# A change to a kernel

A Trainium2 kernel in raw Bass. Each change is traced through the code before it is run; then its result is given, and at the end why.

## The inputs

From the reference program:

~~~python
D_MODEL = 1024
BATCH = 1
SEQ = 128
DEPTH = 1
DEC_BATCH = 1
DEC_SEQ = 1024
PAST_LEN = 256
GRID_W = 64
CONV_W = D_MODEL // 2
DN_HEADS = 4
DK = 128
DV = 128
QK_W = DN_HEADS * DK
V_W = DN_HEADS * DV
D_MIX = CONV_W + V_W
D_FF = ((8 * D_MODEL // 3 + 127) // 128) * 128
CHUNK = 64
EPS = 1e-6
IN_COLS = 3 * CONV_W + 2 * QK_W + 2 * V_W + 4 * DN_HEADS
kernel_name = "hybrid_conv_gdn_diffusion_step"
_drawn_inputs = setup_inputs
def setup_inputs(seed: int = 0) -> dict:
    key = jax.random.key(seed)
    ks = jax.random.split(key, 24)
    nrm = lambda k, shape, s: jax.random.normal(k, shape, jnp.float32) * s
    dt = jnp.exp(jax.random.uniform(ks[10], (DEPTH, 2, DN_HEADS), jnp.float32,
                                    np.log(1e-3), np.log(1e-1)))
    return {
        "x_prompt": nrm(ks[0], (BATCH, SEQ, D_MODEL), 1.0),
        "x_sample": nrm(ks[1], (DEC_BATCH, DEC_SEQ, D_MODEL), 1.0),
        "state_deltanet": nrm(ks[2], (DEC_BATCH, DEPTH, 2, DN_HEADS, DK, DV), 0.3),
        "c": nrm(ks[3], (DEC_BATCH, D_MODEL), 1.0),
        "c_ctx": nrm(ks[4], (D_MODEL,), 1.0),
        "w_ada": nrm(ks[5], (DEPTH, D_MODEL, 6 * D_MODEL), 0.5 * D_MODEL ** -0.5),
        "b_ada": nrm(ks[6], (DEPTH, 6 * D_MODEL), 0.02),
        "norm1_w": 1.0 + nrm(ks[7], (DEPTH, D_MODEL), 0.02),
        "w_in": nrm(ks[8], (DEPTH, D_MODEL, IN_COLS), D_MODEL ** -0.5),
        "conv_a_w": nrm(ks[9], (DEPTH, 3, CONV_W), 0.5),
        "qkv_conv_w": nrm(ks[11], (DEPTH, 3, 2 * QK_W + V_W), 0.5),
        "a_log": jnp.log(jax.random.uniform(ks[12], (DEPTH, 2, DN_HEADS), jnp.float32, 1.0, 16.0)),
        "dt_bias": dt + jnp.log(-jnp.expm1(-dt)),
        "o_norm_w": 1.0 + nrm(ks[13], (DEPTH, DV), 0.02),
        "w_out": nrm(ks[14], (DEPTH, D_MIX, D_MODEL), D_MIX ** -0.5),
        "norm2_w": 1.0 + nrm(ks[15], (DEPTH, D_MODEL), 0.02),
        "w_up": nrm(ks[16], (DEPTH, D_MODEL, 2 * D_FF), D_MODEL ** -0.5),
        "ffn_conv_w": nrm(ks[17], (DEPTH, 3, 3, D_FF), 1.0 / 3.0),
        "w_down": nrm(ks[18], (DEPTH, D_FF, D_MODEL), D_FF ** -0.5),
        "final_norm_w": 1.0 + nrm(ks[19], (D_MODEL,), 0.02),
    }
def setup_inputs(seed=0):
    import zlib
    import numpy as np
    out = dict(_drawn_inputs(seed))
    spreads = {}
    factors = {'state_deltanet': 2.838, 'o_norm_w': 22.394, 'norm2_w': 8.0, 'final_norm_w': 8.153}
    for name, (base, spread) in spreads.items():
        noise = np.random.default_rng([zlib.crc32(name.encode()), seed]).standard_normal(out[name].shape)
        drawn = base * np.exp(spread * noise) if base else spread * noise
        out[name] = __import__('jax').numpy.asarray(drawn.astype(out[name].dtype))
    for name, factor in factors.items():
        out[name] = (out[name] * factor).astype(out[name].dtype)
    return out
~~~

## The kernel

This version passes the check below. Parts that the changes do not touch are left out, as marked.

~~~python
import numpy as np
import concourse.bass as bass
from concourse import mybir
from concourse.alu_op_type import AluOpType as ALU
F32 = mybir.dt.float32
F32R = mybir.dt.float32r
I32 = mybir.dt.int32
ACT = mybir.ActivationFunctionType
P = 128
D = 1024
KT = D // P
LAT, CTX = 1024, 128
T = LAT + CTX
TW = 384
NT = T // TW
# ... lines 16 to 23 left out
C_BADA, C_N1, C_N2, C_NF, C_CA, C_QK, C_ON, C_C, C_CC, C_FFN = 0, 48, 56, 64, 72, 84, 120, 121, 129, 137
# ... lines 25 to 28 left out
MATS = ["ident", "ones", "UI", "LI", "US", "LS", "CB0", "CB1", "E0", "E1", "I0", "I1", "D32", "OU", "OL"]
C_SUB = C_MAT + len(MATS) * P
Q = 32
N_CONST = C_SUB + 3 * Q
# ... lines 33 to 38 left out
GROUPS = 5
# ... lines 40 to 43 left out
U_FFN = U_OUT + N_OUT
U_TAIL = U_FFN + 1 + 12 * GROUPS
N_SPLIT = U_TAIL + 5
B_FFN = U_FFN
B_TAIL = B_FFN + 1 + 16 * GROUPS
B_NORM = 16
N_UNITS = N_ADA + N_SPLIT
def constants():
    p, f = np.meshgrid(np.arange(P), np.arange(P), indexing="ij")
    same = (p // CH) == (f // CH)
    m = {"ident": p == f, "ones": p >= 0, "UI": same & (p <= f), "LI": same & (p >= f),
# ... lines 55 to 84 left out
def build(nc, const, preds, xT, s0, wts, y_out, s_out, yc_d, g_d):
# ... lines 86 to 88 left out
    def place(name, shape, dt, off=None):
        n = 4
        for s in shape[1:]:
            n *= s
        if off is None:
            off = at[0]
            at[0] += (n + 31) // 32 * 32
        return nc.alloc_sbuf_tensor_at(name, shape, dt, offset=off)
    cst = place("cst", [P, N_CONST], F32)
    prd = place("prd", [P, 2 * len(LEVELS), Q], I32)
    mod = place("mod", [P, 48, 2], F32)
    sc1 = place("sc1", [P, KT, 2], F32)
    sc2 = place("sc2", [P, KT, 2], F32)
    scT = place("scT", [P, KT, 2], F32)
# ... lines 103 to 110 left out
    def blk(n):
        return R0 + n * BLK
    assert blk(35) < 229344
    hH = place("hH", [P, KT, T], F32R, blk(0))
    hL = place("hL", [P, KT, T], F32R, blk(8))
    X = place("X", [P, KT, T], F32, blk(16))
    QKV = place("QKV", [P, 12, T], F32, blk(16))
    sq = place("sq", [P, 2, T], F32, blk(28))
    rstd = place("rstd", [P, T], F32, blk(30))
    ub = place("ub", [P, 2, T], F32, blk(31))
    ss = place("ss", [P, T], F32, blk(15))
# ... lines 122 to 148 left out
    dl = []
# ... lines 150 to 158 left out
    for d in range(2):
# ... lines 160 to 163 left out
        for nm in ("Sa", "Sb"):
            b[nm] = tail_place(f"{nm}{d}", [P, H, P])
        b["QE"], b["Xf"], b["vb"] = b["kbg"], b["A"], b["R1"]
        for nm in ("T", "Tt", "X"):
# ... lines 168 to 170 left out
        dl.append(b)
# ... lines 172 to 174 left out
    pH = place("pH", [P, 4, T], F32R, blk(24))
    pL = place("pL", [P, 4, T], F32R, blk(28))
    GS = (ROWS + 2) * (GRID + 2)
    G = place("G", [P, GS + ZC], F32, blk(32))
    fa = place("fa", [P, 2, T], F32, blk(32) + ((GS + ZC) * 4 + 31) // 32 * 32)
    sq2 = place("sq2", [P, 2, T], F32, blk(24))
    rstd2 = place("rstd2", [P, T], F32, blk(26))
    ub2 = place("ub2", [P, 2, T], F32, blk(27))
    ss2 = place("ss2", [P, T], F32, blk(29))
# ... lines 184 to 190 stand in the diff
        return cst[:, k:k + P]
    def pred(level, upper):
        return prd[:, 2 * level + upper, :]
    def bank3(side, n):
# ... lines 195 to 206 stand in the diff
        dot[0] += 1
        o = dots[0:1, dot[0]:dot[0] + 1]
        if eng is nc.gpsimd:
            nc.gpsimd.tensor_tensor(o, biases[0:1, 0:1], biases[0:1, 0:1], ALU.add)
        else:
            nc.vector.memset(o, 0.0)
    def units(eng, lo, hi, body):
        n = (hi - lo) // 4
        if n > 1:
# ... lines 216 to 240 left out
    with nc.Block() as block:
        @block.sync
        def _(sp):
            sp.dma_start(cst[:], const).then_inc(s["cst_in"], 16)
            def load(w, w4, i):
                sp.dma_start(raw[:, w4 % RAW, :], wts[w]).then_inc(raw_in[w4 % RAW], 16)
            for w in range(RAW):
                load(w, w, 0)
            sp.dma_start(X[:, 0:4, :], xT[:, 0:4, :]).then_inc(s["x_in"], 16)
            def after_ada(w, w4, i):
                sp.wait_ge(s["ada_used"], w - RAW + 1)
                load(w, w4, i)
            def after_split(w, w4, i):
                sp.wait_ge(s["wl_ready"], w - RAW - N_ADA + 1)
                load(w, w4, i)
            units(sp, RAW, N_ADA + RAW, after_ada)
            ahead = N_ADA + U_OUT + 2 + RAW
            units(sp, N_ADA + RAW, ahead, after_split)
            for d in range(2):
                sp.wait_ge(SEM["dve", False], (TT_ - 1) * N_STEP["dve", False] + STEP["dve", "cp", d])
            sp.dma_start(og[:], g_d).then_inc(s["gt_in"], 16)
            sp.dma_start(X[:], xT).then_inc(s["x2_in"], 16)
            sp.wait_ge(SEM["dve", True], TT_ * N_STEP["dve", True])
            for d in range(2):
                sp.dma_start(s_out[:, d, :, :], dl[d]["Sa"][:]).then_inc(s[f"st_out{d}"], 16)
# ... lines 266 to 275 stand in the diff
                    scan = name.isupper()
                    if scan not in parts:
                        continue
                    t = tile if scan else (tile[0], tile[1] + 1)
                    for d in range(2):
                        def after(e, of, dd, back=0):
                            if isinstance(t[0], int) and t[1] < back:
                                return
                            n = N_STEP[e, of.isupper()]
                            eng.wait_ge(SEM[e, of.isupper()], t[0] * n + ((t[1] - back) * n + STEP[e, of, dd]))
                        stage(name, d, t, after).then_inc(SEM[me, scan], 1)
            run((0, -1), (False,))
            if ahead_of_scan:
                ahead_of_scan()
            run((0, 0), (False, True))
            with eng.Fori(1, TT_ - 2) as i:
                run((i, 0), (False, True))
            run((0, TT_ - 2), (False, True))
            if between:
                between()
            run((0, TT_ - 1), (True,))
# ... lines 297 to 303 left out
        def cols_of(t, d, lo, n):
            x = place_of(t, d)
            return slice(x * P + lo, x * P + lo + n) if isinstance(x, int) else bass.ds(x * P + lo, n)
        def at_of(x):
            return slice(x, x + 1) if isinstance(x, int) else bass.ds(x, 1)
# ... lines 309 to 321 left out
        def mask4(m):
            return mat(m).rearrange("p (b n) -> p b n", n=Q).unsqueeze(1).broadcast_to([P, H, P // Q, Q])
        def rows(k, d):
            c = k if d == 0 else 1 - k
            return c, slice(CH * c, CH * c + CH)
        GG, NG, GE, BG, BT, KE, CD0, CD1 = range(0, 32, 4)
        def delta_pool(pool):
            gp = nc.gpsimd
            def stage(name, d, t, after):
                b = dl[d]
# ... lines 332 to 336 left out
                if name == "CD":
                    after("dve", "SU1", d, 1)
                    plain(pool)
                    return gp.tensor_copy(b["cd"][:].unsqueeze(1), SC[:, at_of(place_of(t, d)), d, CD0:CD0 + 8])
                if name == "qd":
                    after("act", "eg", d)
                    after("dve", "cp", d)
                    after("pe", "O1", d, 1)
                    return gp.tensor_tensor(b["QD"][:], b["QE"][:], b["qkv"][:, 0:H, :], ALU.mult)
# ... lines 346 to 354 stand in the diff
            act.wait_ge(side_free[(N_Z - 1) % 2], (N_Z - 1) // 2 + 1)
            def stage(name, d, t, after):
                b = dl[d]
                sc = b["sc"]
                P0, P1 = 4 * d, 4 * d + 1
                if name == "eg":
                    after("pe", "gb", d)
                    after("pe", "wT", d, 1)
                    return A(b["QE"][:], heads(P0), ACT.Exp)
# ... lines 364 to 369 left out
                if name == "nc":
                    after("dve", "a", d)
                    after("pe", "y3", d, 1)
                    for q in range(0, P, Q):
                        last = A(b["X"][q:q + Q], b["A"][q:q + Q, :, q:q + Q], ACT.Copy)
# ... lines 375 to 390 left out
                if name[:2] == "xc":
                    after("pe", "x" + name[2:], d)
                    return A(b["X"][:], small(P1), ACT.Copy, scale=-1.0)
# ... lines 394 to 400 left out
            delta_run(act, "act", stage)
        def delta_dve(dve):
            V = nc.vector
            dve.wait_ge(s["prd_in"], 16)
            def stage(name, d, t, after):
                b = dl[d]
# ... lines 407 to 413 left out
                if name == "g1":
                    after("act", "eg", d)
                    after("pe", "u", d, 1)
                    return V.tensor_tensor(b["R1"][:], heads(P0), bh(mat(f"E{d}")), ALU.add)
                if name == "g2":
                    after("dve", "pt", d, 1)
                    return V.tensor_tensor(b["R2"][:], heads(P0), bh(mat(f"I{d}")), ALU.add)
# ... lines 421 to 424 left out
                    return V.tensor_tensor(b["A"][:], heads(P1), b["R1"][:], ALU.mult)
# ... lines 426 to 430 left out
                if name == "at32":
                    after("pe", "trA", d)
                    after("pe", "x3", d, 1)
                    return V.tensor_tensor(b["AT32"][:], heads(P1), bh(mat("D32")), ALU.mult)
                if name == "t0":
# ... lines 436 to 439 left out
                    return V.tensor_tensor(b["T"][:], b["X"][:], bh(cst[:, k:k + Q]), ALU.mult)
                if name == "t1":
                    after("dve", "t0", d)
                    return V.tensor_tensor(b["T"][:], b["T"][:], bh(cst[:, C_SUB:C_SUB + Q]), ALU.add)
# ... lines 444 to 485 left out
                cur, new = (b["Sa"], b["Sb"]) if k == 0 else (b["Sb"], b["Sa"])
# ... lines 487 to 506 left out
            def ahead_of_scan():
                dve.wait_ge(s["gate_out"], 16 * N_GATE)
                V.memset(oT[:], 0.0).then_inc(s["oz"], 1)
                dve.wait_ge(s["oz"], 2)
            def between():
# ... lines 512 to 514 left out
                V.memset(dl[0]["Sa"][:], 0.0)
                V.memset(dl[1]["Sa"][:], 0.0).then_inc(s["oz"], 1)
            delta_run(dve, "dve", stage, ahead_of_scan, between)
        def delta_pe(pe):
            M = nc.tensor.matmul
            def stage(name, d, t, after):
                b = dl[d]
                P0, P1, S0, S1 = range(4 * d, 4 * d + 4)
                def four(k, left, right, rows=slice(0, P)):
                    for h in range(H):
                        last = M(ps[:, k, h * P:h * P + P], left[rows, h, :],
                                 right[rows, h, :], start=True, stop=True)
                    return last
                def four_small(k, left, right):
                    for h in range(H):
                        last = M(ps[:, k, h * P:h * P + P], left[:, h, :], right.rearrange("p h n -> p (h n)"),
                                 start=True, stop=True)
                    return last
                def turn(k, x, h0=0):
                    for h in range(H):
                        last = nc.tensor.transpose(ps[:, k, h * P:h * P + P], x[:, h0 + h, :], mat("ident"))
                    return last
                q, k_ = b["qkv"][:, 0:H, :], b["qkv"][:, H:2 * H, :]
                if name == "gb":
                    after("pool", "sc", d)
                    after("act", "uc", d, 1)
                    for h in range(H):
                        last = nc.tensor.transpose(ps[:, P0, h * P:h * P + P],
                                                   b["sc"][:, GG + h:GG + h + 1].broadcast_to([P, P]), mat("ident"))
# ... lines 544 to 573 left out
                if name[0] == "y":
# ... lines 575 to 577 left out
                    return four_small(P1, b["TT"], b["X"])
# ... lines 579 to 587 left out
                cur = b["Sa"] if k == 0 else b["Sb"]
                if name[:2] == "WS":
                    after("act", "wc", d)
                    if k == 0:
                        after("dve", "SU1", d, 1)
                        if isinstance(t[0], int) and t[1] == 0:
                            pe.wait_ge(s[f"s0_in{d}"], 16)
# ... lines 595 to 608 left out
                for h in range(H):
                    last = M(ps[:, S0, h * P + c * CH:h * P + c * CH + CH], cur[:, h, :],
                             b["QD"][:, h, c * CH:c * CH + CH], start=(k == 0 and h == 0), stop=False)
                for h in range(H if k else 0):
                    last = M(ps[:, S0, h * P:h * P + P], b["vnew"][:, h, :], b["PT"][:, h, :],
                             start=False, stop=(h == H - 1))
                return last
            delta_run(pe, "pe", stage)
        @block.gpsimd
        def _(pool):
            pool.dma_start(X[:, 4:8, :], xT[:, 4:8, :]).then_inc(s["x_in1"], 16)
# ... lines 620 to 636 left out
            for g in range(N_GATE):
                w = U_GATE + g
                low(w + 2, w + 2)
                pool.wait_ge(side_free[w % 2], w // 2 + 1)
# ... lines 641 to 652 left out
            def p_low(f, slot, cnt):
                pool.wait_ge(s["pH_ready"], cnt)
                nc.gpsimd.tensor_tensor(pL[:, slot, :], fa[:, f % 2, :], pH[:, slot, :].bitcast(F32),
                                        ALU.subtract).then_inc(s["pL_ready"], 1)
# ... lines 657 to 671 left out
        def _(act):
# ... lines 673 to 675 left out
            for k, col in enumerate((C_C, C_CC)):
                last = A(scT[:, :, k], cst[:, col:col + KT], ACT.Tanh, scale=0.5)
            last.then_inc(s["act_step"], 1)
# ... lines 679 to 682 left out
                for j in range(2):
                    last = A(modrow[:, m % 2, 512 * j:512 * j + 512], ps[0:2, 4 + 2 * (m % 2) + j, :], ACT.Copy)
                last.then_inc(s["modrow_ready"], 1)
            astep = Tally(s["act_step"])
            astep.n = 1
            def square(k, b, sqb, total):
                if k == 0:
                    act.wait_ge(s["x_in"] if b < 4 else s["x_in1"], 16)
                else:
# ... lines 692 to 702 stand in the diff
                A(rs[:], rs[:], ACT.Exp, scale=-0.5).then_inc(s["rstd_ready"], 1)
            def norm_high(k, ubuf, shift):
                act.wait_ge(s["mod_ready"], 2)
                for b in range(KT):
                    act.wait_ge(s["u_ready"], 8 * k + b + 1)
                    A(hH[:, b, 0:LAT], ubuf[:, b % 2, 0:LAT], ACT.Identity, bias=mod[:, shift * 8 + b, 0:1])
                    A(hH[:, b, LAT:T], ubuf[:, b % 2, LAT:T], ACT.Identity,
                      bias=mod[:, shift * 8 + b, 1:2]).then_inc(s["hH_ready"], 1)
            for b in range(KT):
                square(0, b, sq, ss)
            ada_rows(0)
            ada_rows(1)
            norm_rstd(0, rstd, 0)
# ... lines 716 to 723 left out
            def evac_rows(side, dst_s, dst_c, row):
                per = TW // GRID
                for n in range(NT):
                    rows = min(per, ROWS - n * per)
                    A(dst_s[:, row + n * per:row + n * per + rows, 1:GRID + 1],
                      bank3(side, n)[:, 0:rows * GRID].rearrange("p (r c) -> p r c", c=GRID), ACT.Copy)
                return A(dst_c[:, 1:CTX + 1], bank3(side, NT - 1)[:, LAT - (NT - 1) * TW:TW], ACT.Copy)
# ... lines 731 to 733 left out
            def qkv_block(b, b4, i):
                act.wait_ge(s["blk_done"], b + 1)
# ... lines 736 to 738 left out
                evac_rows(b4 % 2, zs, zc, 0).then_inc(side_free[b4 % 2], 1)
# ... lines 740 to 748 left out
            def norm_qk(n):
# ... lines 750 to 752 left out
                A(qn[:], QKV[:, n, :], ACT.Square).then_inc(s["qs_ready"], 1)
                for j in range(NT):
                    act.wait_ge(s["qs_done"], NT * n + (j + 1 if j < 1 else NT))
                    A(qn[:, j * TW:j * TW + TW], ps[:, 6 + (NT * n + j) % 2, 0:TW], ACT.Ln,
                      bias=biases[:, 0:1]).then_inc(s["qs_read"], 1)
                act.wait_ge(s["qs_read"], NT * n + NT)
                A(qn[:], qn[:], ACT.Exp, scale=-0.5, bias=(biases[:, 1:2] if n < H else 0.0)).then_inc(s["qr_ready"], 1)
            b = N_QKV
            act.wait_ge(s["blk_done"], b + 1)
            high(b + 2, b + 2, 0)
            for n in range(NT):
                last = A(abT[:, n * TW:n * TW + TW], bank3(b % 2, n)[0:16], ACT.Copy)
            last.then_inc(side_free[b % 2], 1)
            for j in range(4):
                for k in range(3):
                    b = U_CONV + 3 * j + k
                    act.wait_ge(s["blk_done"], b + 1)
                    high(b + 2, b + 2, 0)
                    if k == 0:
                        if j:
                            act.wait_ge(s["yc_out1"], 16 * j)
                        for n in range(NT):
                            last = A(ccb[:, n * TW:n * TW + TW], bank3(b % 2, n), ACT.Copy)
                        last.then_inc(side_free[b % 2], 1)
                    if k == 2:
                        act.wait_ge(side_free[b % 2], b // 2 + 1)
# ... lines 779 to 784 left out
            def table_exps():
# ... lines 786 to 793 left out
                A(cst[:, C_ALOG:C_ALOG + 8], cst[:, C_ALOG:C_ALOG + 8], ACT.Exp).then_inc(s["g_act"], 1)
# ... lines 795 to 808 left out
            for g in range(N_GATE):
                b = U_GATE + g
                act.wait_ge(s["blk_done"], b + 1)
# ... lines 812 to 815 left out
                if g:
                    act.wait_ge(side_free[(b - 1) % 2], (b - 1) // 2 + 1)
                for n in range(NT):
                    last = A(tb[:, n * TW:n * TW + TW], bank3(b % 2, n), ACT.Tanh, scale=0.5)
# ... lines 820 to 826 left out
            for h in range(H):
                A(osq[:, h, :], oT[:, h, :], ACT.Square).then_inc(s["o_sq"], 1)
            for h in range(H):
                act.wait_ge(s["o_st"], h + 1)
                for n in range(NT):
                    last = A(ors[:, h, n * TW:n * TW + TW], bank3(h % 2, n), ACT.Ln, scale=1.0 / P,
                             bias=biases[:, 0:1])
                last.then_inc(s["o_ln"], 1)
            for h in range(H):
                act.wait_ge(s["o_ln"], h + 1)
                A(ors[:, h, :], ors[:, h, :], ACT.Exp, scale=-0.5).then_inc(s["o_rs"], 1)
            for h in range(H):
                act.wait_ge(s["o_m"], h + 1)
                A(hH[:, 4 + h, :], oT[:, h, :], ACT.Copy).then_inc(s["mixH"], 1)
            for b in range(U_OUT, U_FFN):
# ... lines 842 to 848 stand in the diff
            act.wait_ge(s["ffn_init"], 1)
            def gt_block(f, side):
                if not isinstance(f, int) or f:
                    act.wait_ge(s["fc_done"], f)
                evac_rows(side, gs, gc, 1).then_inc(side_free[side], 1)
            def gelu(f, f4):
                act.wait_ge(s["fc_done"], f + 1)
                A(fa[:, f4 % 2, :], fa[:, f4 % 2, :], ACT.Gelu_apprx_tanh).then_inc(s["gelu_done"], 1)
            def p_high(f, f4, slot, side, nfree):
                act.wait_ge(side_free[side], nfree)
                A(pH[:, slot, :], fa[:, f4 % 2, :], ACT.Copy).then_inc(s["pH_ready"], 1)
            act.wait_ge(s["blk_done"], B_FFN + 1)
            high(U_FFN + 2, U_FFN + 2, 0)
            gt_block(0, B_FFN % 2)
            with act.Fori(0, GROUPS) as g:
                ub0, b0 = U_FFN + 1, B_FFN + 1
                for f in range(4):
                    act.wait_ge(s["blk_done"], g * 16 + (b0 + 2 * f + 1))
# ... lines 867 to 869 left out
                    act.wait_ge(s["blk_done"], g * 16 + (b0 + 2 * f + 2))
                    high(g * 12 + (ub0 + 2 * f + 3), ub0 + 2 * f + 3, g * 3)
                    p_high(g * 4 + f, f, f, (b0 + 2 * f + 1) % 2, g * 8 + ((b0 + 2 * f + 1) // 2 + 1))
                for j in range(4):
                    act.wait_ge(s["blk_done"], g * 16 + (b0 + 8 + 2 * j + 2))
                    high(g * 12 + (ub0 + 8 + j + 2), ub0 + 8 + j + 2, g * 3)
            f0 = 4 * GROUPS
            act.wait_ge(s["blk_done"], B_TAIL + 1)
            high(U_TAIL + 2, U_TAIL + 2, 0)
            gelu(f0, f0)
            gt_block(f0 + 1, B_TAIL % 2)
            act.wait_ge(s["blk_done"], B_TAIL + 2)
            high(U_TAIL + 3, U_TAIL + 3, 0)
            p_high(f0, f0, 0, (B_TAIL + 1) % 2, (B_TAIL + 1) // 2 + 1)
            gelu(f0 + 1, f0 + 1)
            act.wait_ge(s["blk_done"], B_TAIL + 3)
            high(U_TAIL + 4, U_TAIL + 4, 0)
# ... lines 887 to 893 stand in the diff
            V.memset(biases[:, 0:1], EPS)
            V.memset(biases[:, 1:2], -0.5 * float(np.log(P)))
            V.memset(biases[:, 2:3], 1.0).then_inc(s["bias_set"], 1)
            dve.wait_ge(s["cst_in"], 16)
            V.tensor_scalar(wqk[:], cst[:, C_QK:C_QK + 36], 0.5, None, ALU.mult)
            V.tensor_scalar(onw[:], cst[:, C_ON:C_ON + 1], 0.5, None, ALU.mult).then_inc(s["oz"], 1)
            dve.wait_ge(s["act_step"], 1)
            dve.wait_ge(s["oz"], 1)
            for k, col in enumerate((C_C, C_CC)):
                last = V.scalar_tensor_tensor(scT[:, :, k], scT[:, :, k], 1.0, cst[:, col:col + KT], ALU.add, ALU.mult)
# ... lines 904 to 906 left out
            def add_bias(lo, hi, n):
                dve.wait_ge(s["modps_ready"], hi)
                V.tensor_tensor(mod[:, 8 * lo:8 * hi, :],
                                ps[:, 3, 16 * lo:16 * hi].rearrange("p (b k) -> p b k", k=2),
                                cst[:, C_BADA + 8 * lo:C_BADA + 8 * hi].unsqueeze(2).broadcast_to([P, 8 * (hi - lo), 2]),
                                ALU.add).then_inc(s["mod_ready"], 1)
                dve.wait_ge(s["mod_ready"], n)
            def scale_of(dst, row, col):
                V.scalar_tensor_tensor(dst[:], mod[:, 8 * row:8 * row + 8, :], 1.0,
                                       cst[:, col:col + 8].unsqueeze(2).broadcast_to([P, 8, 2]),
                                       ALU.add, ALU.mult).then_inc(s["mod_ready"], 1)
            def norm_apply(k, scl, ubuf, rs, shift):
                dve.wait_ge(s["rstd_ready"], k + 1)
                def u_of(b):
                    if b >= 2:
                        dve.wait_ge(s["hL_ready"], 8 * k + b - 1)
                    for which, (lo, hi) in enumerate(((0, LAT), (LAT, T))):
                        last = V.scalar_tensor_tensor(ubuf[:, b % 2, lo:hi], X[:, b, lo:hi], scl[:, b, which:which + 1],
                                                      rs[:, lo:hi], ALU.mult, ALU.mult)
                    last.then_inc(s["u_ready"], 1)
                u_of(0)
                for b in range(KT):
                    if b + 1 < KT:
                        u_of(b + 1)
                    dve.wait_ge(s["hH_ready"], 8 * k + b + 1)
                    dve.wait_ge(s["u_ready"], 8 * k + b + 1)
                    for which, (lo, hi) in enumerate(((0, LAT), (LAT, T))):
                        last = V.scalar_tensor_tensor(hL[:, b, lo:hi], ubuf[:, b % 2, lo:hi],
                                                      mod[:, shift * 8 + b, which:which + 1],
# ... lines 936 to 946 stand in the diff
            dve.wait_ge(s["mod_ready"], 2)
            norm_apply(0, sc1, ub, rstd, 0)
            add_bias(2, 6, 3)
            scale_of(sc2, 4, C_N2)
            dve.wait_ge(s["hL_ready"], 8)
            V.memset(zp[:], 0.0).then_inc(s["z_init"], 1)
            zs = zp[:, 0:ZS].rearrange("p (r c) -> p r c", c=GRID + 2)
            zc = zp[:, ZS:ZS + ZC]
            step = Tally(s["dve_step"])
# ... lines 956 to 967 left out
            def qkv_block(b, b4, chain):
                dve.wait_ge(side_free[b4 % 2], b4 // 2 + 1 if isinstance(b, int) else chain.i * 2 + b4 // 2 + 1)
# ... lines 970 to 978 left out
            chain = Tally(s["conv_step"])
# ... lines 980 to 991 left out
            for j in range(4):
# ... lines 993 to 995 left out
                dve.wait_ge(side_free[b % 2], b // 2 + 1)
                b += 1
                dve.wait_ge(s["blk_done"], b + 1)
                dve.wait_ge(s["conv_done"], N_QKV + j)
                per = TW // GRID
                for n in range(NT):
                    rows = min(per, ROWS - n * per)
                    V.tensor_tensor(zs[:, n * per:n * per + rows, 1:GRID + 1],
                                    bank3(b % 2, n)[:, 0:rows * GRID].rearrange("p (r c) -> p r c", c=GRID),
                                    ccb[:, n * TW:n * TW + rows * GRID].rearrange("p (r c) -> p r c", c=GRID), ALU.mult)
                V.tensor_tensor(zc[:, 1:CTX + 1], bank3(b % 2, NT - 1)[:, TW - CTX:TW], ccb[:, LAT:T],
                                ALU.mult).then_inc(side_free[b % 2], 1)
                dve.wait_ge(side_free[b % 2], b // 2 + 1)
                dve.wait_ge(s["qkv_done"], N_QKV)
                if j:
                    dve.wait_ge(side_free[(b - 2) % 2], (b - 2) // 2 + 1)
                norm_qk(b)
                conv3(chain, lambda t: cst[:, C_CA + 4 * t + j:C_CA + 4 * t + j + 1], s["conv_done"])
                b += 1
                dve.wait_ge(s["blk_done"], b + 1)
                dve.wait_ge(s["conv_done"], N_QKV + j + 1)
                for n in range(NT):
                    last = V.tensor_tensor(ccb[:, n * TW:n * TW + TW], bank3(b % 2, n), acc[:, n * TW:n * TW + TW],
                                           ALU.mult)
                last.then_inc(side_free[b % 2], 1)
# ... lines 1021 to 1024 left out
            def table_alpha():
                ab = ps[:, 6, 0:TT_ * 16].rearrange("p (t c) -> p t c", c=16)
                dve.wait_ge(s["g_act"], 1)
                b8 = lambda col: cst[:, col:col + 8].unsqueeze(1).broadcast_to([P, TT_, 8])
# ... lines 1029 to 1044 left out
            for g in range(N_GATE):
# ... lines 1046 to 1049 left out
                else:
                    dve.wait_ge(side_free[(b - 1) % 2], (b - 1) // 2 + 1)
                for n in range(NT):
                    last = V.scalar_tensor_tensor(acc[:, n * TW:n * TW + TW], tb[:, n * TW:n * TW + TW], 1.0,
                                                  bank3(b % 2, n), ALU.add, ALU.mult)
                last.then_inc(side_free[b % 2], 1)
# ... lines 1056 to 1062 left out
            for h in range(H):
                dve.wait_ge(s["o_rs"], h + 1)
                step.inc(V.tensor_tensor(oT[:, h, :], oT[:, h, :], ors[:, h, :], ALU.mult))
                dve.wait_ge(s["dve_step"], step.value())
                V.scalar_tensor_tensor(oT[:, h, :], oT[:, h, :], onw[:, 0:1], og[:, h, :], ALU.mult,
                                       ALU.mult).then_inc(s["o_m"], 1)
            def residual(b, side, ob, gate):
                xs = (lambda lo, hi: X[:, ob, lo:hi])
                for n in range(NT):
                    lo, hi = n * TW, min((n + 1) * TW, LAT)
                    last = V.scalar_tensor_tensor(xs(lo, hi), bank3(side, n)[:, 0:hi - lo], mod[:, gate * 8 + ob, 0:1],
                                                  xs(lo, hi), ALU.mult, ALU.add)
                last = V.scalar_tensor_tensor(xs(LAT, T), bank3(side, NT - 1)[:, TW - CTX:TW],
                                              mod[:, gate * 8 + ob, 1:2], xs(LAT, T), ALU.mult, ALU.add)
                last.then_inc(side_free[side], 1)
# ... lines 1078 to 1088 stand in the diff
            V.memset(G[:], 0.0).then_inc(s["ffn_init"], 1)
            gs = G[:, 0:GS].rearrange("p (r c) -> p r c", c=GRID + 2)
            gc = G[:, GS:GS + ZC]
            fch = Tally(s["dve_step"])
            fch.n = step.n
            def conv9(f, f4, side, nfree):
                dve.wait_ge(side_free[side], nfree)
                dst = fa[:, f4 % 2, 0:LAT].rearrange("p (r c) -> p r c", c=GRID)
                dctx = fa[:, f4 % 2, LAT:T]
                w = (lambda t: cst[:, C_FFN + FB * t + f:C_FFN + FB * t + f + 1]) if isinstance(f, int) else \
                    (lambda t: cst[:, bass.ds(f + (C_FFN + FB * t), 1)])
                first = True
                for dy in range(3):
                    for dx in range(3):
# ... lines 1103 to 1114 left out
                        else:
                            fch.inc(last)
                            dve.wait_ge(s["dve_step"], fch.value())
            def product(f, f4, side, ndone):
                dve.wait_ge(s["gelu_done"], f + 1)
                dve.wait_ge(s["blk_done"], ndone)
                for n in range(NT):
                    last = V.tensor_tensor(fa[:, f4 % 2, n * TW:n * TW + TW], fa[:, f4 % 2, n * TW:n * TW + TW],
                                           bank3(side, n), ALU.mult)
                last.then_inc(side_free[side], 1)
            conv9(0, 0, B_FFN % 2, B_FFN // 2 + 1)
            def group(g, dyn):
                b0 = B_FFN + 1
                for f in range(4):
                    fi = g * 4 + f
                    bg = b0 + 2 * f
                    if dyn or f:
                        dve.wait_ge(s["pL_ready"], g * 4 + f)
                    conv9(g * 4 + (f + 1), f + 1, bg % 2, g * 8 + (bg // 2 + 1))
                    product(fi, f, (bg + 1) % 2, g * 16 + (bg + 2))
                for ob in range(KT):
                    b = b0 + 8 + ob
                    dve.wait_ge(s["blk_done"], g * 16 + (b + 1))
                    residual(b, b % 2, ob, 5)
            group(0, False)
            with dve.Fori(1, GROUPS) as g:
                fch.enter(g - 1, 32)
                group(g, True)
                fch.leave(GROUPS - 1)
            f0 = 4 * GROUPS
            dve.wait_ge(s["pL_ready"], f0)
            conv9(f0 + 1, f0 + 1, B_TAIL % 2, B_TAIL // 2 + 1)
            product(f0, f0, (B_TAIL + 1) % 2, B_TAIL + 2)
# ... lines 1148 to 1164 stand in the diff
            M = nc.tensor.matmul
            def ada(m):
                for kt in range(KT):
                    u = 8 * m + kt
                    pe.wait_ge(raw_in[u % RAW], (u // RAW + 1) * 16)
                    for j in range(2):
                        last = M(ps[0:2, 4 + 2 * (m % 2) + j, :], scT[:, kt, :], raw[:, u % RAW, 512 * j:512 * j + 512],
                                 start=(kt == 0), stop=(kt == KT - 1))
                    last.then_inc(s["ada_used"], 1)
            def turn(m):
                pe.wait_ge(s["modrow_ready"], m + 1)
                for b in range(KT):
# ... lines 1177 to 1193 stand in the diff
                    turn(m - 1)
            turn(5)
            pe.wait_ge(s["mod_ready"], 3)
            def product_step(side, k, kts, left, right):
                rh, rl = right(k)
                for w, lo in ((wH, False), (wL, True)):
                    lhs = left(w, k)
                    for n in range(NT):
                        c = slice(n * TW, n * TW + TW)
                        last = M(bank3(side, n), lhs, rh[:, c], start=(k == 0 and not lo),
                                 stop=(lo and k == kts - 1))
                        if not lo:
                            M(bank3(side, n), lhs, rl[:, c], start=False, stop=False)
                return last
            def product_block(side, kts, left, right, ready):
                for k in range(kts):
                    ready(k)
                    last = product_step(side, k, kts, left, right)
                last.then_inc(s["blk_done"], 1)
# ... lines 1213 to 1216 left out
            def model_block(u, u4, free, ready):
                pe.wait_ge(s["wl_ready"], u + 1)
                if free[1] is not None:
                    pe.wait_ge(side_free[free[0]], free[1])
                product_block(free[0], KT, w_of(u4), h_of, ready)
            def model_pair(u, b, ready):
                for k in range(KT):
                    ready(k)
                    for o in range(2):
                        if k == 0:
                            pe.wait_ge(s["wl_ready"], u + o + 1)
                            if b + o >= 2:
                                pe.wait_ge(side_free[(b + o) % 2], (b + o) // 2)
                        last = product_step((b + o) % 2, k, KT, w_of(u + o), h_of)
                        if k == KT - 1:
                            last.then_inc(s["blk_done"], 1)
            no_wait = lambda k: None
            h1_ready = lambda k: pe.wait_ge(s["hL_ready"], k + 1)
# ... lines 1235 to 1239 left out
            def norm_qk(k, n, base):
# ... lines 1241 to 1243 left out
                m = NT * n + j
                if j == 0:
                    pe.wait_ge(s["qs_ready"], base + (n + 1))
                if n or j == 2 or not isinstance(base, int):
                    pe.wait_ge(s["qs_read"], base * NT + (m - 1))
                M(ps[:, 6 + m % 2, 0:TW], mat("ones"), qn[:, j * TW:j * TW + TW], start=True,
# ... lines 1250 to 1255 left out
            def table_turn():
                pe.wait_ge(side_free[N_QKV % 2], N_QKV // 2 + 1)
                pe.wait_ge(s["qs_read"], 2 * H * NT)
                for t in range(TT_):
                    last = M(ps[:, 6, 16 * t:16 * t + 16], abT[:, t * P:t * P + P], mat("ident")[0:16, 0:16],
                             start=True, stop=True)
                last.then_inc(s["abt_ready"], 1)
            def table_sums():
                pe.wait_ge(s["g_dve"], 4)
                for d in range(2):
                    for k, m in enumerate((("UI", "LS"), ("LI", "US"))[d]):
                        M(ps[:, 7, 72 * k:72 * k + 72].rearrange("p (t c) -> p t c", c=8)[:, :, 4 * d:4 * d + 4],
                          mat(m), la[:, :, 4 * d:4 * d + 4], start=True, stop=True)
                for k in range(2):
                    last = M(ps[:, 7, 144 + 72 * k:216 + 72 * k], mat(f"CB{k}"), la[:].rearrange("p t c -> p (t c)"),
# ... lines 1271 to 1277 left out
            for h in range(H):
# ... lines 1279 to 1281 left out
                for n in range(NT):
                    last = M(bank3(h % 2, n), mat("ones"), osq[:, h, n * TW:n * TW + TW], start=True, stop=True)
                last.then_inc(s["o_st"], 1)
            pe.wait_ge(s["o_ln"], H)
            def mix_ready(k):
                if k < 4:
                    pe.wait_ge(s[f"yH_in{k // 2}"], 16)
                    pe.wait_ge(s[f"yL_in{k // 2}"], 16)
                else:
                    pe.wait_ge(s["mixL"], k - 3)
# ... lines 1292 to 1299 stand in the diff
                return pH[:, k, :], pL[:, k, :]
            def down(u, u4, b, bdyn, fis, width, p0, first):
                left = lambda o: lambda w, k: w[:, u4 % 2, (k * width + o) * P:(k * width + o) * P + P]
                pe.wait_ge(s["wl_ready"], u + 1)
                if first:
                    pe.wait_ge(s["pL_ready"], p0 + (fis - 1))
                    for o in range(2):
                        pe.wait_ge(side_free[(b + o) % 2], bdyn + (b + o) // 2)
                        for k in range(fis - 1):
                            product_step((b + o) % 2, k, fis, left(o), p_of)
                    pe.wait_ge(s["pL_ready"], p0 + fis)
                    for o in range(2):
                        product_step((b + o) % 2, fis - 1, fis, left(o), p_of).then_inc(s["blk_done"], 1)
                for o in range(2 if first else 0, width):
                    pe.wait_ge(side_free[(b + o) % 2], bdyn + (b + o) // 2)
                    product_block((b + o) % 2, fis, left(o), p_of, no_wait)
            with pe.Fori(0, GROUPS) as g:
                for k in range(1, 8):
                    u, b = U_FFN + 1 + k, B_FFN + 1 + k
                    model_block(g * 12 + u, u, (b % 2, g * 8 + b // 2), no_wait)
                for j in range(4):
                    u, b = U_FFN + 9 + j, B_FFN + 9 + 2 * j
                    down(g * 12 + u, u, b, g * 8, 4, 2, g * 4, j == 0)
                u, b = U_FFN + 13, B_FFN + 17
                model_block(g * 12 + u, u, (b % 2, g * 8 + b // 2), no_wait)
            for k in range(1, 3):
# ... lines 1326 to 1333 stand in the diff
    from concourse.bass_utils import run_bass_kernel_spmd
    f = lambda a: np.asarray(a, dtype=np.float32)
    cols = lambda a: f(a).reshape(-1, P).T
    mats, preds, ind = constants()
    rep = lambda a: np.broadcast_to(f(a).reshape(1, -1), (P, 2 * H))
    const = np.ascontiguousarray(np.concatenate([
        cols(b_ada), cols(norm1_w), cols(norm2_w), cols(final_norm_w), cols(conv_a_w), cols(qkv_conv_w),
        cols(o_norm_w), cols(c), cols(c_ctx), cols(ffn_conv_w), rep(dt_bias), rep(a_log), ind, mats], 1))
    assert const.shape[1] == N_CONST
    tok = np.concatenate([f(x_sample)[0], f(x_prompt)[0]], 0)
    xT = np.ascontiguousarray(tok.T.reshape(KT, P, T).transpose(1, 0, 2))
    s0 = np.ascontiguousarray(f(state_deltanet)[0, 0].transpose(2, 0, 1, 3))
# ... lines 1346 to 1350 left out
    us = [wa[k * P:k * P + P, m * D:m * D + D] for m in range(6) for k in range(KT)]
    blk = lambda lo: unit(wi[:, lo:lo + P])
# ... lines 1353 to 1360 left out
    us += [unit(wo[:, b * P:b * P + P]) for b in range(KT)]
# ... lines 1362 to 1374 left out
    ins = {"const": const, "preds": preds.reshape(P, -1, Q), "xT": xT, "s0": s0, "wts": wts}
    dts = {"preds": I32}
    args = [nc.dram_tensor(k, v.shape, dts.get(k, F32), kind="ExternalInput").ap() for k, v in ins.items()]
    y = nc.dram_tensor("y", (P, KT, T), F32, kind="ExternalOutput").ap()
# ... lines 1379 to 1386 left out
~~~

## The check

Each version is built for the chip and then run in the instruction-level simulator with its race detector on. The run must end, and the outputs must be finite and agree with the reference within bounds. A version can fail by a data race, a semaphore race, a deadlock, NaN or inf, wrong values, a read of memory that it has not written, or a refusal by the build. The simulator fills memory that was never written with NaN and refuses most reads of bytes that still belong to an earlier tile.

## Change 1, to the kernel above

~~~diff
--- before.py
+++ after.py
@@ -184,7 +184,6 @@
     ss3 = place("ss3", [P, T], F32, blk(5))
     sq3 = place("sq3", [P, 2, T], F32, blk(0))
     rstd3 = place("rstd3", [P, T], F32, blk(2))
-    yb = place("yb", [P, 2, T], F32, blk(3))
     ps = nc.alloc_psum_tensor("ps", [P, 8, 512], F32)
     def mat(name):
         k = C_MAT + MATS.index(name) * P
@@ -195,12 +194,13 @@
         return ps[:, 3 * side + n, 0:TW]
     names = ("cst_in prd_in x_in x_in1 s0_in0 s0_in1 st_out0 st_out1 bias_set z_init ffn_init oz "
              "wh_ready wl_ready ada_used modrow_ready modps_ready mod_ready qs_ready qs_done qs_read qr_ready qm_done sc_ready sq_ready "
-             "sq_used st_done rstd_ready u_ready hH_ready hL_ready blk_done side_free0 side_free1 conv_step "
+             "sq_used sq_last st_done rstd_ready u_ready hH_ready hL_ready blk_done side_free0 side_free1 conv_step "
              "conv_done tanh_done qkv_done yc_out0 yc_out1 yc_high yc_low gate_out abt_ready g_act g_dve g_pe sc_tab pre_pe pre_act pre_dve "
              "pre_pool scan_pe scan_dve scan_pool x2_in yH_in0 yH_in1 yL_in0 yL_in1 gt_in o_sq o_st o_ln o_rs o_m mixH mixL fc_done gelu_done "
-             "pH_ready pL_ready y_ready y_out0 y_out1 dve_step act_step").split()
+             "pH_ready pL_ready y_ready dve_step act_step").split()
     s = {n: nc.alloc_semaphore(n) for n in names}
     raw_in = [nc.alloc_semaphore(f"raw_in{k}") for k in range(RAW)]
+    y_sent = [nc.alloc_semaphore(f"y_sent{b}") for b in range(KT)]
     side_free = [s["side_free0"], s["side_free1"]]
     dot = [0]
     def plain(eng):
@@ -266,10 +266,11 @@
             units(sp, ahead, N_UNITS, after_split)
             for b in range(KT):
                 sp.wait_ge(s["y_ready"], b + 1)
-                sp.dma_start(y_out[:, b, :], yb[:, b % 2, :]).then_inc(s[f"y_out{b % 2}"], 16)
-            for k in range(2):
-                sp.wait_ge(s[f"y_out{k}"], 16 * KT // 2)
-                sp.wait_ge(s[f"st_out{k}"], 16)
+                sp.dma_start(y_out[:, b, :], X[:, b, :]).then_inc(y_sent[b], 16)
+            for b in range(KT):
+                sp.wait_ge(y_sent[b], 16)
+            for d in range(2):
+                sp.wait_ge(s[f"st_out{d}"], 16)
         def delta_run(eng, me, stage, ahead_of_scan=None, between=None):
             def run(tile, parts):
                 for name in ORDER[me]:
@@ -346,9 +347,10 @@
                 after("act", "at", d)
                 return gp.tensor_tensor(b["AT"][:], b["AT"][:], bh(mat(("OU", "OL")[d])), ALU.mult)
             pool.wait_ge(s["sc_tab"], 1)
-            for d in range(2):
-                pool.dma_start(dl[d]["Sa"][:], s0[:, d, :, :]).then_inc(s[f"s0_in{d}"], 16)
-            delta_run(pool, "pool", stage)
+            def ahead_of_scan():
+                for d in range(2):
+                    pool.dma_start(dl[d]["Sa"][:], s0[:, d, :, :]).then_inc(s[f"s0_in{d}"], 16)
+            delta_run(pool, "pool", stage, ahead_of_scan)
         def delta_act(act):
             A = nc.scalar.activation
             act.wait_ge(s["qkv_done"], N_QKV)
@@ -692,11 +694,16 @@
                     xb = (U_OUT, B_TAIL + 3)[k - 1] + b
                     act.wait_ge(side_free[xb % 2], xb // 2 + 1)
                 if b >= 3:
-                    act.wait_ge(s["sq_used"], 7 * k + b - 2)
-                A(sqb[:, b % 2, :] if b else total[:], X[:, b, :], ACT.Square).then_inc(s["sq_ready"], 1)
+                    act.wait_ge(s["sq_used"], 6 * k + b - 2)
+                if b < KT - 1:
+                    A(sqb[:, b % 2, :] if b else total[:], X[:, b, :], ACT.Square).then_inc(s["sq_ready"], 1)
+                else:
+                    for n in range(NT):
+                        c = slice(n * TW, n * TW + TW)
+                        A(sqb[:, b % 2, c], X[:, b, c], ACT.Square).then_inc(s["sq_last"], 1)
             def norm_rstd(k, rs, side):
-                act.wait_ge(s["st_done"], k + 1)
                 for n in range(NT):
+                    act.wait_ge(s["st_done"], NT * k + n + 1)
                     last = A(rs[:, n * TW:n * TW + TW], bank3(side, n), ACT.Ln, scale=1.0 / D, bias=biases[:, 0:1])
                 astep.inc(last)
                 act.wait_ge(s["act_step"], astep.value())
@@ -842,7 +849,7 @@
                 act.wait_ge(s["blk_done"], b + 1)
                 high(b + 2, b + 2, 0)
                 square(1, b - U_OUT, sq2, ss2)
-            norm_rstd(1, rstd2, 1)
+            norm_rstd(1, rstd2, 0)
             norm_high(1, ub2, 3)
             gs = G[:, 0:GS].rearrange("p (r c) -> p r c", c=GRID + 2)
             gc = G[:, GS:GS + ZC]
@@ -887,7 +894,7 @@
             p_high(f0 + 1, f0 + 1, 1, (B_TAIL + 2) % 2, (B_TAIL + 2) // 2 + 1)
             for b in range(KT):
                 square(2, b, sq3, ss3)
-            norm_rstd(2, rstd3, 1)
+            norm_rstd(2, rstd3, 0)
         @block.vector
         def _(dve):
             V = nc.vector
@@ -936,11 +943,11 @@
                                                       hH[:, b, lo:hi].bitcast(F32), ALU.add, ALU.subtract)
                     last.then_inc(s["hL_ready"], 1)
             def add_square(k, b, sqb, total):
-                dve.wait_ge(s["sq_ready"], 8 * k + b + 1)
+                dve.wait_ge(s["sq_ready"], 7 * k + b + 1)
                 if b > 1:
-                    dve.wait_ge(s["sq_used"], 7 * k + b - 1)
+                    dve.wait_ge(s["sq_used"], 6 * k + b - 1)
                 V.tensor_tensor(total[:], total[:], sqb[:, b % 2, :], ALU.add).then_inc(s["sq_used"], 1)
-            for b in range(1, KT):
+            for b in range(1, KT - 1):
                 add_square(0, b, sq, ss)
             add_bias(0, 2, 1)
             scale_of(sc1, 1, C_N1)
@@ -1078,11 +1085,10 @@
             dve.wait_ge(s["x2_in"], 16)
             for ob in range(KT):
                 b = U_OUT + ob
+                if ob > 1:
+                    add_square(1, ob - 1, sq2, ss2)
                 dve.wait_ge(s["blk_done"], b + 1)
                 residual(b, b % 2, ob, 2)
-                if ob > 1:
-                    add_square(1, ob - 1, sq2, ss2)
-            add_square(1, KT - 1, sq2, ss2)
             dve.wait_ge(side_free[(U_FFN - 1) % 2], (U_FFN - 1) // 2 + 1)
             norm_apply(1, sc2, ub2, rstd2, 3)
             dve.wait_ge(s["hL_ready"], 16)
@@ -1148,17 +1154,14 @@
             product(f0 + 1, f0 + 1, (B_TAIL + 2) % 2, B_TAIL + 3)
             for ob in range(KT):
                 b = B_TAIL + 3 + ob
+                if ob > 1:
+                    add_square(2, ob - 1, sq3, ss3)
                 dve.wait_ge(s["blk_done"], b + 1)
                 residual(b, b % 2, ob, 5)
-                if ob > 1:
-                    add_square(2, ob - 1, sq3, ss3)
-            add_square(2, KT - 1, sq3, ss3)
             dve.wait_ge(side_free[(B_TAIL + 10) % 2], (B_TAIL + 10) // 2 + 1)
             dve.wait_ge(s["rstd_ready"], 3)
             for b in range(KT):
-                if b >= 2:
-                    dve.wait_ge(s[f"y_out{b % 2}"], 16 * (b // 2))
-                V.scalar_tensor_tensor(yb[:, b % 2, :], X[:, b, :], cst[:, C_NF + b:C_NF + b + 1], rstd3[:],
+                V.scalar_tensor_tensor(X[:, b, :], X[:, b, :], cst[:, C_NF + b:C_NF + b + 1], rstd3[:],
                                        ALU.mult, ALU.mult).then_inc(s["y_ready"], 1)
         @block.tensor
         def _(pe):
@@ -1177,17 +1180,20 @@
                     last = M(ps[:, 3, 16 * m + 2 * b:16 * m + 2 * b + 2], modrow[:, m % 2, P * b:P * b + P],
                              mat("ident")[0:2, 0:2], start=True, stop=True)
                 last.then_inc(s["modps_ready"], 1)
-            def stats(k, total, side):
-                pe.wait_ge(s["sq_used"], 7 * k + 7)
+            def stats(k, total, last_sq, side):
+                pe.wait_ge(s["sq_used"], 6 * k + 6)
                 for n in range(NT):
-                    last = M(bank3(side, n), mat("ones"), total[:, n * TW:n * TW + TW], start=True, stop=True)
-                last.then_inc(s["st_done"], 1)
+                    M(bank3(side, n), mat("ones"), total[:, n * TW:n * TW + TW], start=True, stop=False)
+                for n in range(NT):
+                    pe.wait_ge(s["sq_last"], NT * k + n + 1)
+                    M(bank3(side, n), mat("ones"), last_sq[:, n * TW:n * TW + TW], start=False,
+                      stop=True).then_inc(s["st_done"], 1)
             pe.wait_ge(s["sc_ready"], 2)
             ada(0)
             ada(1)
             turn(0)
             turn(1)
-            stats(0, ss, 0)
+            stats(0, ss, sq[:, 1, :], 0)
             for m in range(2, 6):
                 ada(m)
                 if m >= 3:
@@ -1292,8 +1298,8 @@
             model_pair(U_OUT, U_OUT, mix_ready)
             for u in range(U_OUT + 2, U_FFN):
                 model_block(u, u, (u % 2, u // 2), no_wait)
-            pe.wait_ge(side_free[1], (B_FFN - 2) // 2 + 1)
-            stats(1, ss2, 1)
+            pe.wait_ge(side_free[(B_FFN - 2) % 2], (B_FFN - 2) // 2 + 1)
+            stats(1, ss2, sq2[:, 1, :], 0)
             pe.wait_ge(s["rstd_ready"], 2)
             model_pair(U_FFN, B_FFN, lambda k: pe.wait_ge(s["hL_ready"], 9 + k))
             def p_of(k):
@@ -1326,8 +1332,8 @@
                 model_block(U_TAIL + k, U_TAIL + k, ((B_TAIL + k) % 2, (B_TAIL + k) // 2), no_wait)
             for j in range(2):
                 down(U_TAIL + 3 + j, U_TAIL + 3 + j, B_TAIL + 3 + 4 * j, 0, 2, 4, 4 * GROUPS, j == 0)
-            pe.wait_ge(side_free[1], (B_TAIL + 9) // 2 + 1)
-            stats(2, ss3, 1)
+            pe.wait_ge(side_free[(B_TAIL + 9) % 2], (B_TAIL + 9) // 2 + 1)
+            stats(2, ss3, sq3[:, 1, :], 0)
 def kernel(x_prompt, x_sample, state_deltanet, c, c_ctx, w_ada, b_ada, norm1_w, w_in, conv_a_w, qkv_conv_w,
            a_log, dt_bias, o_norm_w, w_out, norm2_w, w_up, ffn_conv_w, w_down, final_norm_w):
     import concourse.bacc as bacc
~~~

### Trace

1. The hunks, in order:
 - `yb` is removed, and with it blk(3).
 - Semaphores: `sq_last` is new, `y_out0/1` go, and eight `y_sent` appear.
 - sync sends y from `X[:, b, :]`, one semaphore per block.
 - The pool DMA of `Sa` moves into `ahead_of_scan`.
 - ACT `square`: block 7 is cut into three 384-column pieces on `sq_last`. `sq_used` thresholds go from 7k to 6k. `norm_rstd` waits per bank.
 - `norm_rstd(1)` and `norm_rstd(2)` read side 0.
 - DVE `add_square` runs for b = 1..6 only, and ahead of the residual.
 - The final product is written in place into X.
 - PE `stats` accumulates two matmuls per bank. Stats 1 and 2 move to side 0, and their waits become `side_free[(B_FFN - 2) % 2]` and `side_free[(B_TAIL + 9) % 2]`.

2. Do the counts of `sq_ready` and `sq_used` fit? Per norm, ACT increments `sq_ready` for b = 0..6, which is 7. DVE waits `7 * k + b + 1`: b=1 at k=0 gives 2, b=6 gives 7, and k=1, b=1 gives 9. `sq_used` rises 6 per norm. `b > 1` waits `6 * k + b - 1`: at k=0, b=2 gives 1, and at k=1, b=6 gives 11. The counts fit.

3. Is a slot of `sqb` overwritten early? Square b=3 writes slot 1 after `sq_used >= 6k + 1`, when add 1 has read it. Square b=7 writes slot 1 after `6k + 5`, when add 5 has read it. Slot 1 at the end is the `sq[:, 1, :]` that `stats` reads, and each piece is written under `sq_last` before `NT * k + n + 1`. For k=2, n=2 that is 9, and 3*3 increments exist. `st_done` is likewise 1..9. These pieces agree.

4. PSUM accumulation in `stats`: each bank gets `start=True` from `total`, then `start=False` from the last square. The Trainium skill's PSUM page says a first matmul clears the bits of its bank, and later ones add where they are set. The three groups sit in three different banks, so none clears another. ACT's Ln of bank n waits for that bank's second matmul. The arithmetic is the old sum split in two, with operands of the same fp32 type, so it holds.

5. Can the reordered DVE loop block? At ob=2 it waits for square 1, and ACT runs that after `side_free` of block U_OUT+1, incremented by residual 1. At ob=7 it waits for square 6, which needs residual 6, already issued. ACT's path to square 6 needs only `blk_done` and that `side_free`. No cycle is found.

6. Output in place: DVE writes `X[:, b, :]` and increments `y_ready`; sync sends the same bytes. Nobody writes X afterwards, and each DMA has its own semaphore awaited at 16. ACT's reads of X for the squares end before `rstd_ready` 3, through `sq_last`, `st_done` and the Ln. The states are awaited too. This closes.

7. `Sa` load: pool runs the pre part of tile (0,-1), then starts the DMA. PE waits `s0_in{d}` at 16 before WS at k = 0 on the first tile, and that wait remains. Pool's pre part does not need `s0_in` in the printed lines. The load is later, but its consumers still wait.

8. Which side does block B_FFN-2 use? The definitions of `U_OUT` and its predecessors are left out, so the count comes from printed uses. `QKV` has 12 blocks and `C_QK` holds 36 columns = 3*12, so `N_QKV` = 12. One unit `b = N_QKV` gives `abT`. `U_CONV + 3 * j + k` gives 12, and the gates are V_W/128 = 4. That is 29, and IN_COLS agrees: 1536 + 1024 + 1024 + 16 = 3600 = 28*128 + 16. `us += ... for b in range(KT)` adds 8, so U_FFN = B_FFN = 37. Then B_FFN-2 = 35, on side 1, and the last output block 36 is on side 0.

9. The old code put stats 1 on side 1, freed by block 35: `side_free[1]` at 35//2+1 = 18. The new line still waits `side_free[1] >= 18`, but `stats(1, ss2, sq2[:, 1, :], 0)` writes banks 0, 1, 2. What covers block 36 in those banks? Its release would be `side_free[0] >= 19`, and PE does not wait for that.

10. Does `sq_used` cover it instead? `stats` waits `sq_used >= 6*1+6 = 12`. The twelfth increment is `add_square(1, 6, ...)`. In the DVE loop at ob=7 this now stands before `dve.wait_ge(s["blk_done"], b + 1)` and `residual(b, b % 2, ob, 2)` with b=36. So the increment arrives before DVE has read banks 0..2. `sq_last` does cover it, since square 7 waits `side_free[0] >= 19`, but only the second three matmuls wait on it. The first three, with `start=True`, do not.

11. By hand: PE finishes block 36 and increments `blk_done` to 37. `side_free[1]` is 18 after residual 35 and `sq_used` is 12 after add 6. PE may then write ps banks 0, 1, 2, while DVE's residual 36 reads `bank3(0, n)` in the same banks and partitions. No edge orders the two. The PSUM page says different engines on one bank and quadrant at once collide. If PE is ahead, the block is also overwritten before it is read.

12. The tail repeats this: B_TAIL = 37 + 1 + 80 = 118. B_TAIL+9 = 127 lies on side 1 with count 64, and the last block 128 is on side 0. Stats 2 writes side 0 after `sq_used >= 18`, which precedes residual 128. The same hole is there.

13. Weighing: the counts, split squares, output path and moved state load hold. The first fault met is the unordered PE write of banks 0..2 against DVE's read of output block 36. It is there on any schedule, since no chain orders the pair. The one uncertainty is the parity, inferred from unit counts. It is backed by the old literal `side_free[1]` naming exactly block 35 and, in the tail, block 127. The race detector should report the PSUM access before any value is compared.

Verdict before the run: it fails with a data race (chance of passing: 7 in 100).

### Result

The version failed with a data race.

~~~text
PsumBankConflict: PSUM bank conflict (core 0): DVE READ(ps) and the earlier PE WRITE(ps) both use PSUM bank 0, partitions 0-31, and nothing orders them: the earlier instruction is PE instruction #4666 and engine DVE is only synchronized with PE instructions through #4665.
Prior Instruction I-8152 :  PE Matmult wait:S[sq_used]>=12 out=[dt.float32@ps_set:[[4096, 128], [1, 384]]] in=[dt.float32@ss2_138_set:[[1152, 128], [1, 384]], dt.float32@cst_49_set+481:[[2369, 128], [1, 128]]] start_tensor_calc=True stop_tensor_calc=False tile_size=(128, 128) tile_position=(0, 0) 
Current Instruction I-3581 : DVE TensorScalarPtr wait:S[blk_done]>=37 out=[dt.float32@X_64_set+8064:[[9216, 128], [1, 384]]] in=[dt.float32@ps_set:[[4096, 128], [1, 384]], dt.float32@mod_51_set+46:[[96, 128], [1, 1]], dt.float32@X_64_set+8064:[[9216, 128], [1, 384]]] op0=AluOpType.mult reverse0=False op1=AluOpType.add reverse1=False apply_transpose=False is_tensor_scalar_addr=False is_scalar_tensor_tensor=True is_tensor_tensor_scan=False negate_second_output=False 
~~~

## Trying a fix

Steps 9 to 11 found it: PE #4666, at `sq_used` >= 12, opens bank 0 from `ss2` while DVE's residual 36, at `blk_done` >= 37, reads it. Side 1, which block 35 frees, keeps the early matmuls; step 12's tail twin moves likewise.

~~~diff
--- before.py
+++ after.py
@@ -850,5 +850,5 @@
                 high(b + 2, b + 2, 0)
                 square(1, b - U_OUT, sq2, ss2)
-            norm_rstd(1, rstd2, 0)
+            norm_rstd(1, rstd2, 1)
             norm_high(1, ub2, 3)
             gs = G[:, 0:GS].rearrange("p (r c) -> p r c", c=GRID + 2)
@@ -895,5 +895,5 @@
             for b in range(KT):
                 square(2, b, sq3, ss3)
-            norm_rstd(2, rstd3, 0)
+            norm_rstd(2, rstd3, 1)
         @block.vector
         def _(dve):
@@ -1300,5 +1300,5 @@
                 model_block(u, u, (u % 2, u // 2), no_wait)
             pe.wait_ge(side_free[(B_FFN - 2) % 2], (B_FFN - 2) // 2 + 1)
-            stats(1, ss2, sq2[:, 1, :], 0)
+            stats(1, ss2, sq2[:, 1, :], 1)
             pe.wait_ge(s["rstd_ready"], 2)
             model_pair(U_FFN, B_FFN, lambda k: pe.wait_ge(s["hL_ready"], 9 + k))
@@ -1334,5 +1334,5 @@
                 down(U_TAIL + 3 + j, U_TAIL + 3 + j, B_TAIL + 3 + 4 * j, 0, 2, 4, 4 * GROUPS, j == 0)
             pe.wait_ge(side_free[(B_TAIL + 9) % 2], (B_TAIL + 9) // 2 + 1)
-            stats(2, ss3, sq3[:, 1, :], 0)
+            stats(2, ss3, sq3[:, 1, :], 1)
 def kernel(x_prompt, x_sample, state_deltanet, c, c_ctx, w_ada, b_ada, norm1_w, w_in, conv_a_w, qkv_conv_w,
            a_log, dt_bias, o_norm_w, w_out, norm2_w, w_up, ffn_conv_w, w_down, final_norm_w):
~~~

The waits on blocks 35 and 127 now release the banks 3 to 5 that `stats` writes, while DVE reads blocks 36 and 128 in banks 0 to 2. `norm_rstd` reads the same side as its `stats`, and no count changes. The remaining risk is a fault after PE #4666 that the stop hid, in the tail squares or the in-place output; the printed waits order both, so a pass is likely. Chance of passing: 91 in 100.

The patched version passed the check.

The pass confirms that side 1 closes the reported pair and that nothing behind PE #4666 stopped the check; the patched version was not run on a chip. It cures the fault: PE's first three matmuls write banks 3 to 5 after their last reader. The change's move of stats 1 and 2 to side 0 is given up, the early `start=True` matmuls stay. The tail hunks were not tested alone. No other place to mend shows.

## Why change 1 failed

The rule is the Trainium skill's PSUM page: two engines that use one bank and quadrant have to be ordered. Here the awaited release is that of block 35, which DVE gives before it reads block 36, so it does not order that read before PE's write.

Before the change two things protected these lines. `stats` wrote side 1, which the awaited `side_free[1]` covers. Its `sq_used` wait, at 7 * 1 + 7 = 14, also came after the last residual, because `add_square(1, KT - 1, sq2, ss2)` stood behind the loop. The change took away both.

A chip would be harmed as well: by that page a collision raises an error and can corrupt the read, and the `start=True` matmul can overwrite block 36 before it is read (not run).

The trace in hindsight. The verdict before the run was right, and steps 9 to 11 decided it. The message's `blk_done>=37` is block 36, which confirms the parity inferred in step 8 from unit counts. Step 7 rests on pool lines that are left out; the patched version passes with the moved state load. Step 5 says that ACT's path to square 6 needs only `blk_done` and `side_free`, which leaves out two calls: `square` also waits for `sq_used` at 6 * 1 + 6 - 2 = 10, which `add_square(1, 4, ...)` gives at ob=5, and `high(b + 2, b + 2, 0)` stands before it, with its body left out. The first wait closes no cycle, and the patched version ran to its end. Step 12's second fault, the early write against the read of block 128, follows by the same arithmetic but was never reached by the failing run; the patched version lacks it, since its `stats(2, ...)` is on side 1.

To carry over. When a reduction's last term is taken off the counter a consumer waits on, or its add is moved ahead of a PSUM read, check whether that count had also ordered the consumer after the read, and see that the `side_free` actually awaited, or some other wait before the first write, comes after the last read of the banks written.
